# Transformer block: adaptive norms, attention and convolution mixer, two gated feed-forwards

A Trainium2 kernel in Tile, and a series of changes to it. Each change is traced through the code, then its result is given.

The kernel keeps activations feature-major in two 512-token blocks `L0` and `L1`, with a 256-token context block `CX`, and runs one feed-forward, a mixer of attention and convolution, and a second feed-forward. In the feed-forward, matrix operands are split into a high and a low F32R part, and each 128-deep product is three matmuls summed in PSUM. The feed-forward forms seven kinds of products (`KINDS`) over 11 pairs of hidden blocks: `phase_a` writes the gated results to the DRAM tiles `gq`, and `phase_b` reads them back through `prep_b`, which runs up to three steps ahead, against rows of `wo` loaded by `wblk`. Pair 0 is computed without the seven-product scheme, and the generator `pair0`, advanced by the side callbacks, derives its missing kinds. Tagged tiles share a fixed number of slots, and the framework derives every semaphore from the recorded accesses, those to DRAM tiles included.

## The inputs

The reference program's inputs, by name, type and shape:

~~~text
x: float32 [1, 1024, 1024]
c: float32 [1, 1024]
ctx: float32 [1, 256, 1024]
c_ctx: float32 [1024]
w_ada: float32 [1, 1024, 9216]
b_ada: float32 [1, 9216]
norm_ffn1: float32 [1, 1024]
w_ffn1_in: float32 [1, 1024, 5632]
w_ffn1_out: float32 [1, 2816, 1024]
norm_mix: float32 [1, 1024]
w_mix_in: float32 [1, 1024, 2304]
q_norm: float32 [1, 64]
k_norm: float32 [1, 64]
conv_w: float32 [1, 3, 512]
attn_out_norm: float32 [1, 512]
conv_out_norm: float32 [1, 512]
w_mix_out: float32 [1, 1024, 1024]
norm_ffn2: float32 [1, 1024]
w_ffn2_in: float32 [1, 1024, 5632]
w_ffn2_out: float32 [1, 2816, 1024]
final_norm: float32 [1024]
~~~

## The kernel

This version passes the check below. Parts that the changes do not touch are left out, as marked.

~~~python
from contextlib import ExitStack
import concourse.bass as bass
from concourse import mybir
from concourse._compat import with_exitstack
F32 = mybir.dt.float32
F32R = mybir.dt.float32r
AF = mybir.ActivationFunctionType
ALU = mybir.AluOpType
AX = mybir.AxisListType
P = 128
D = 1024
KD = D // P
SEQ = 1024
CTX = 256
DFF = 2816
NF = DFF // P
HD = 64
EPS = 1e-6
SCALE = HD ** -0.5
NKEY = SEQ + CTX
NKT = NKEY // P
@with_exitstack
# ... lines 23 to 39 left out
):
    nc = tc.nc
    pe, act, dve, sp = nc.tensor, nc.scalar, nc.vector, nc.sync
    base = ctx.enter_context(tc.tile_pool(name="base", bufs=1))
    wp = ctx.enter_context(tc.tile_pool(name="wp", bufs=1))
    tp = ctx.enter_context(tc.tile_pool(name="tp", bufs=1))
    def slot(tag, shape, dt, name):
        return base.tile(shape, dt, tag=tag, name=name)
    def t2(name, shape=None, dt=F32):
        return tp.tile(shape or [P, 512], dt, tag="t2", name=name, bufs=6)
    vec = base.tile([P, NVEC], F32, name="vec")
    sp.dma_start(vec, vec_d)
    cst = base.tile([P, 148], F32, name="cst")
# ... lines 53 to 56 left out
    small = base.tile([P, 3], F32, name="small")
# ... lines 58 to 60 left out
    onesr = base.tile([P, 1], F32R, name="onesr")
    oh = base.tile([P, 4, 4], F32R, name="oh")
# ... lines 63 to 65 left out
    cs = base.tile([P, 2, 8], F32, name="cs")
    mod = base.tile([P, 2, 9, 8], F32, name="mod")
    amod = base.tile([P, 2, 3, 8], F32, name="amod")
    def col(nm, i=0, n=1):
        return vec[:, OFF[nm] + i:OFF[nm] + i + n]
    xs_d = [tc.dram_tile([P, KD, 512], F32, name=f"xs{b}") for b in range(2)]
    psum = ctx.enter_context(tc.tile_pool(name="ps", bufs=1, space=bass.MemoryType.PSUM))
    psbufs = {"in": 4, "o": 3, "m": 1}
    def ps(tag, shape, name):
        return psum.tile(shape, F32, tag=tag, name=name, bufs=psbufs[tag])
    act.activation(cs.rearrange("p a b -> p (a b)"), col("c", 0, 16), AF.Silu)
    dve.tensor_scalar(qgain, col("qn"), SCALE, None, op0=ALU.mult)
    def raw(name):
        return wp.tile([P, 1024], F32, tag="raw", name=name, bufs=3)
# ... lines 80 to 106 left out
    def ada_steps(pairs):
        n = len(pairs)
        acc = wp.tile([P, n, 1024], F32, tag="wu", name="acc", bufs=5)
# ... lines 110 to 156 left out
    def xd(b, d):
        return b.x[d // 4][:, d % 4, :]
    def load_x(b, src, t0):
        v = src.rearrange("(d p) t -> p d t", p=P)
        for h in range(2):
            sp.dma_start(b.x[h], v[:, 4 * h:4 * h + 4, t0:t0 + b.N])
    def rstd_bcast(s, N, nfeat, name, tag="m", r=None):
        nt = N // P
        ss = ps(tag, [P, nt], "ss")
        for t in range(nt):
            pe.matmul(ss[:, t:t + 1], s[:, t * P:(t + 1) * P], ones1, start=True, stop=True)
        return rstd_rb(rstd_sd(ss, N, nfeat), N, tag, r)
    def rstd_sd(ss, N, nfeat):
        nt = N // P
        sd = tp.tile([P, nt], F32, tag="sd", name="sd", bufs=1)
        act.activation(sd, ss, AF.Sqrt, scale=1.0 / nfeat, bias=epst)
        rs = tp.tile([P, nt], F32, tag="rs", name="rs", bufs=2)
        dve.reciprocal(rs, sd)
        return rs
    def rstd_rb(rs, N, tag, r):
        nt = N // P
        rb = ps(tag, [P, N], "rb")
        for t in range(nt):
            pe.transpose(rb[:, t * P:(t + 1) * P], rs[:, t:t + 1].to_broadcast([P, P]), ident)
        if r is None:
            r = tp.tile([P, N], F32, tag="rbs", name="rbs", bufs=1)
        act.copy(r, rb)
        return r
    def sumsq(chunks, N):
        s = t2("ssum", [P, N])
        act.activation(s, chunks[0], AF.Square)
        for ch in chunks[1:]:
            q = t2("sq", [P, N])
            act.activation(q, ch, AF.Square)
            dve.tensor_tensor(s, s, q, op=ALU.add)
        return s
    def split_h(b, dt_name):
        hi = slot(b.htags[0], [P, KD, b.N], F32R, f"h{b.name}h")
        lo = slot(b.htags[1], [P, KD, b.N], F32R, f"h{b.name}l")
        return hi, lo
    def norm_stat_steps(b, r=None, tag="m", e=dve):
        N = b.N
# ... lines 199 to 207 left out
    def norm_chunk(b, which, d, keep=True):
        hi, lo = b.h
        t = t2("nt", [P, b.N]) if keep else xd(b, d)
        dve.scalar_tensor_tensor(t, xd(b, d), amod[:, b.j, which, d:d + 1], b.r, op0=ALU.mult, op1=ALU.mult)
        bias = mod[:, b.j, (0, 3, 6)[which], d:d + 1]
        act.activation(hi[:, d, :], t, AF.Identity, bias=bias)
        dve.scalar_tensor_tensor(lo[:, d, :], t, bias, hi[:, d, :].bitcast(F32), op0=ALU.add, op1=ALU.subtract)
    def norm_mod_steps(b, which, r=None):
        yield from norm_stat_steps(b, r)
# ... lines 217 to 223 left out
    def norm_mod(b, which):
        for _ in norm_mod_steps(b, which):
            pass
    pool = nc.gpsimd
    def wunit(src, shape3, name, side=False):
        r = raw("wr")
        rv = r.rearrange("p (a b) -> p a b", a=shape3) if shape3 else r
        sp.dma_start(rv, src)
        w = wp.tile([P, 2, 1024], F32R, tag="wu", name=name, bufs=5)
        act.copy(w[:, 0, :], r)
        if side:
            pool.scalar_tensor_tensor(w[:, 1, :], r, ones1, w[:, 0, :].bitcast(F32), op0=ALU.mult, op1=ALU.subtract)
        else:
            dve.tensor_tensor(w[:, 1, :], r, w[:, 0, :].bitcast(F32), op=ALU.subtract)
        return w
    def wcols(w_d, c0, name, side=False):
        return wunit(w_d[c0 // P], None, name, side)
    def wrows(w_d, r0, name):
        return wunit(w_d[r0:r0 + P, :], None, name)
# ... lines 243 to 255 left out
    POK = (5,)
    def adv(gen, n=1):
        for _ in range(n):
            if next(gen, "end") == "end":
                return False
        return True
    def split(t, hi, lo):
        act.copy(hi, t)
        dve.tensor_tensor(lo, t, hi.bitcast(F32), op=ALU.subtract)
    class KTiles:
        def __init__(self, f):
            self.f = f
        def __getitem__(self, key):
            return self.f(key[1])
    BANKS = ("in", "in", "in", "in", "o", "o", "o")
    nbank = [0]
    def bank(shape, name):
        nbank[0] += 1
        return ps(BANKS[(nbank[0] - 1) % 7], shape, name)
    KINDS = ("P1", "P6", "P7", "P2", "P5", "P3", "P4")
    class FFN:
        def __init__(self, n, wi, wo, gm, which, names, t4tag, b22tag):
            self.wi, self.wo, self.gm, self.which = wi, wo, gm, which
            self.t4tag, self.b22tag = t4tag, b22tag
            self.cx = "c" in names
            self.fs = [p + NF // 2 * h for p in range(NF // 2) for h in range(2)]
            self.gc = [tc.dram_tile([P, 2, 256], F32, name=f"g{n}c{i}") for i in range(NF // 2)] if self.cx else None
            self.g12 = tc.dram_tile([P, 512], F32, name=f"g{n}b12")
            self.gq = {k: [tc.dram_tile([P, 2, 512], F32, name=f"g{n}{k}{u}") for u in range(NF // 4 + 1)]
                       for k in KINDS}
            self.w = [dict() for _ in range(NF)]
        def load_one(self, f, n):
            self.w[f][n] = wcols(self.wi, self.fs[f] * P + (DFF if n == "u" else 0), "w" + n)
        def store(self, kind, p, t):
            sp.dma_start(self.gq[kind][p // 2][:, p % 2, :], t)
        def spill(self, f, b, t):
            if b is CX:
                sp.dma_start(self.gc[self.fs[f] // 2][:, self.fs[f] % 2, :], t)
            elif b is L0 and f % 2 == 0:
                sp.dma_start(self.g12, t)
            else:
                self.store("P3" if b is L0 else ("P1", "P2")[f % 2], f // 2, t)
        def pair0(self):
            t = {}
            for k in ("P1", "P5", "P2", "P3"):
                t[k] = t2("g0")
                sp.dma_start(t[k], self.g12 if k == "P5" else self.gq[k][0][:, 0, :])
            yield
            b11, b12, b21, b22 = t["P1"], t["P5"], t["P2"], t["P3"]
            t1 = t2("g0t")
            pool.tensor_tensor(t1, b12, b11, op=ALU.subtract)
            self.store("P5", 0, t1)
            pool.tensor_tensor(b12, b22, b12, op=ALU.subtract)
            self.store("P7", 0, b12)
            pool.tensor_tensor(b11, b12, b11, op=ALU.add)
            self.store("P6", 0, b11)
            pool.tensor_tensor(b21, b11, b21, op=ALU.subtract)
            self.store("P4", 0, b21)
            yield
        def gated(self, f, b, pg, pu):
            sg = t2("sg", [P, b.N])
            act.activation(sg, pg, AF.Silu)
            dve.tensor_tensor(sg, sg, pu, op=ALU.mult)
            self.spill(f, b, sg)
        def conv(self, f, b, tag="in"):
            pg = ps(tag, [P, b.N], "pg")
            proj(pg, self.w[f]["g"], b)
            pu = ps(tag, [P, b.N], "pu")
            proj(pu, self.w[f]["u"], b)
            self.gated(f, b, pg, pu)
        def conv_by_k(self, fs, b):
            units = [(f, n) for f in fs for n in ("g", "u")]
            pt = {u: ps("in", [P, 512], "pf") for u in units}
            hi, lo = b.h
            for d in range(KD):
                for f, n in units:
                    w = self.w[f][n]
                    wh = w[:, 0, d * P:(d + 1) * P]
                    wl = w[:, 1, d * P:(d + 1) * P]
# ... lines 335 to 337 left out
                yield
            for f in fs:
                self.gated(f, b, pt[f, "g"], pt[f, "u"])
        def split_l1(self):
            b12 = slot(self.t4tag, [P, 2, 4, 512], F32R, "b12")
            b22 = slot(self.b22tag, [P, 2, 4, 512], F32R, "b22")
            L1.h = tuple(KTiles(lambda k, i=i: b12[:, i, k] if k < 4 else b22[:, i, k - 4]) for i in range(2))
            hi, lo = L0.h
            self.B = {"11": lambda k: (hi[:, k, :], lo[:, k, :]), "21": lambda k: (hi[:, k + 4, :], lo[:, k + 4, :]),
                      "22": lambda k: (b22[:, 0, k], b22[:, 1, k])}
        def tsum_steps(self):
            sh = mod[:, 0, (0, 3, 6)[self.which], :]
            bd = tp.tile([P, 4], F32, tag="bd", name="bd", bufs=1)
            dve.tensor_tensor(bd, sh[:, 4:8], sh[:, 0:4], op=ALU.subtract)
            T1 = [tp.tile([P, 2, 2, 512], F32R, tag="hh", name="T1", bufs=2) for _ in range(2)]
            x0, x1 = L0.x, L1.x
            for k in range(4):
                t11, t21, t12, t22 = x0[0][:, k], x0[1][:, k], x1[0][:, k], x1[1][:, k]
                t = t2("t1f")
                dve.tensor_tensor(t, t12, t11, op=ALU.subtract)
                dve.scalar_tensor_tensor(t12, t22, bd[:, k:k + 1], t12, op0=ALU.add, op1=ALU.subtract)
                dve.scalar_tensor_tensor(t22, t22, sh[:, k + 4:k + 5], t, op0=ALU.add, op1=ALU.subtract)
                dve.scalar_tensor_tensor(t21, t21, sh[:, k + 4:k + 5], t22, op0=ALU.add, op1=ALU.subtract)
                split(t, T1[k // 2][:, k % 2, 0], T1[k // 2][:, k % 2, 1])
                yield
# ... lines 363 to 387 left out
        def load(self, f):
            self.raw = getattr(self, "raw", {})
            if f < NF:
                rg, ru = raw("wr"), raw("wr")
                sp.dma_start(rg, self.wi[self.fs[f]])
                sp.dma_start(ru, self.wi[self.fs[f] + NF])
                self.raw[f] = rg, ru
        def prep(self, f, piece):
            if f >= NF:
                return
            rg, ru = self.raw[f]
            w = self.w[f]
            def wu(n):
                w[n] = wp.tile([P, 2, 1024], F32R, tag="wu", name="w" + n, bufs=5)
                return w[n]
# ... lines 403 to 405 left out
            elif piece == "S":
                e = pool if f == 2 else dve
                for n in ("s1", "s2", "s4"):
                    w[n] = t2(n)
                e.tensor_tensor(w["s1"], ru[:, 0:512], ru[:, 512:1024], op=ALU.add)
                e.tensor_tensor(w["s2"], w["s1"], rg[:, 0:512], op=ALU.subtract)
                e.tensor_tensor(w["s4"], rg[:, 512:1024], w["s2"], op=ALU.subtract)
            elif piece == "sA":
                t = wu("sA")
                split(w["s2"], t[:, 0, 0:512], t[:, 1, 0:512])
                split(w["s1"], t[:, 0, 512:1024], t[:, 1, 512:1024])
            elif piece == "sB":
                t = wu("sB")
                s3 = t2("s3")
                dve.tensor_tensor(s3, rg[:, 0:512], ru[:, 0:512], op=ALU.subtract)
                split(s3, t[:, 0, 0:512], t[:, 1, 0:512])
                split(w["s4"], t[:, 0, 512:1024], t[:, 1, 512:1024])
# ... lines 423 to 426 left out
        def prod(self, pt, f, t, h, B, more=False):
            w = self.w[f][t]
            for k in range(4):
                c = 512 * h + k * P
                hi, lo = self.B[B](k)
                pe.matmul(pt, w[:, 0, c:c + P], hi, start=(k == 0 and not more), stop=False, skip_group_check=more)
                pe.matmul(pt, w[:, 0, c:c + P], lo, start=False, stop=False, skip_group_check=more)
                pe.matmul(pt, w[:, 1, c:c + P], hi, start=False, stop=(k == 3), skip_group_check=more)
        def phase_a(self, f0, side, sched, last):
# ... lines 436 to 439 left out
            for f in range(f0, NF):
                pi, h = divmod(f, 2)
                if f == f0:
                    g11, g12 = tp.tile([P, 512], F32, tag="rbs", name="e1f", bufs=1), ev[:, 0]
                elif h == 0:
                    g11, g12 = g12, g11
                e1, e2, e3 = (ev[:, 1], ev[:, 2], ev[:, 3]) if h else (g11, g12, ev[:, 3])
                for i, m in enumerate(order):
                    if m == "M1":
# ... lines 449 to 467 left out
                    elif m == "M4":
# ... lines 469 to 472 left out
                        if h:
                            self.store("P3", pi, e2)
                            pool.tensor_tensor(g12, e2, g12, op=ALU.subtract)
                            self.store("P7", pi, g12)
                            pool.tensor_tensor(g11, g12, g11, op=ALU.add)
                            self.store("P6", pi, g11)
                    elif m == "M3":
                        self.prod(p5, f, "sB", 1, "22", True)
# ... lines 481 to 500 left out
                    if i == len(order) - 1:
# ... lines 502 to 504 left out
                        if h:
                            pool.tensor_tensor(t, g11, e1, op=ALU.subtract)
                        else:
                            pool.tensor_tensor(t, g12, g11, op=ALU.subtract)
                        self.store("P4" if h else "P5", pi, t)
                        self.load(f + 2)
                    if f == NF - 1:
                        last(i)
                    side(f, i)
        def phase_b_init(self):
            nu = NF // 4 + 1
            self.steps = [("c", i) for i in range(NF if self.cx else 0)] + [(k, u) for k in KINDS for u in range(nu)]
            self.pw, self.pg = {}, {}
            self.nprep, self.ng = 0, 0
            self.grt, self.gst, self.late = None, [], False
            self.R = []
        def res(self, u):
            if not self.R:
                t = slot(L0.htags[0], [P, 4, 1024], F32, "res")
                self.R = [t[:, i] for i in range(4)]
            elif u == 4 and len(self.R) == 4:
                self.R.append(slot("XCa", [P, 1024], F32, "resb"))
            elif u == 5 and len(self.R) == 5:
                self.R.append(tp.tile([P, 512], F32, tag="rbs", name="resc", bufs=1))
            return self.R[u]
        def wblk(self, row, half, u, n):
            r = raw("wr")[:, 0:n]
            f0 = half * (NF // 2) + 2 * u
            sp.dma_start(r.rearrange("p (a c) -> p a c", c=512),
                         self.wo[f0 * P:f0 * P + n // 512 * P, 512 * row:512 * row + 512].rearrange(
                             "(a p) c -> p a c", p=P))
            return r
        def wprod(self, k, u, n):
            w = wp.tile([P, 2, 1024], F32R, tag="wu", name="wo", bufs=5)
            R = self.res(u)
            hi, lo = w[:, 0, 0:n], w[:, 1, 0:n]
            r = self.wblk(int(k in ("P6", "P7", "P4")), int(k in ("P6", "P7", "P4", "P2", "P3")), u, n)
            if k == "P1":
                rk = self.wblk(1, 0, u, n)
                pool.tensor_tensor(R, r, rk, op=ALU.subtract)
            elif k in ("P6", "P3"):
                dve.tensor_tensor(r, r, R, op=ALU.subtract)
            elif k == "P5":
                dve.tensor_tensor(r, r, R, op=ALU.add)
            split(R if k == "P7" else r, hi, lo)
            if k == "P7":
                pool.tensor_tensor(R, r, R, op=ALU.subtract)
            return w
        def prep_b(self, want):
            while self.nprep <= min(want, len(self.steps) - 1):
                s = self.nprep
                self.nprep += 1
                k, i = self.steps[s]
                if k == "c":
                    self.pw[s] = wrows(self.wo, i * P, "wo")
                    n, src = 512, self.gc[i // 2]
                else:
                    n = 1024 if i < NF // 4 else 512
                    self.pw[s] = self.wprod(k, i, n)
                    src = self.gq[k][i][:, 0:n // 512, :]
                if k != "c" or i % 2 == 0:
                    if self.grt is None or (k == "P4" and not self.late):
                        self.late = k == "P4"
                        self.grt = slot(self.t4tag if self.late else L0.htags[1], [P, 4, 1024], F32, "grt")
                    r = self.grt[:, self.ng % 4, 0:n]
                    sp.dma_start(r.rearrange("p (a c) -> p a c", c=256 if k == "c" else 512), src)
                    if self.ng < 2:
                        self.gst.append(tp.tile([P, 2, 1024], F32R, tag="hh", name="gst", bufs=2))
# ... lines 573 to 581 left out
        def evac(self, b, d, o, c=slice(0, None), gm=None):
            x = xd(b, d)[:, c]
            dve.scalar_tensor_tensor(x, o[:, c], mod[:, b.j, self.gm, d:d + 1] if gm is None else gm, x,
                                     op0=ALU.mult, op1=ALU.add)
        def phase_b(self, side, ahead=3):
            s = 0
            if self.cx:
                po = [bank([P, 2, 256], "po") for _ in range(4)]
                for i in range(NF):
                    self.prep_b(s + 2)
                    w, gt = self.pw.pop(s), self.pg[s]
                    for d in range(KD):
# ... lines 594 to 597 left out
                        pe.matmul(o, wh, lo, start=False, stop=False)
                        pe.matmul(o, wl, hi, start=False, stop=(i == NF - 1 and d % 2 == 1))
                    if i < NF - 1:
                        side("c", i)
                    s += 1
                for d in range(KD):
                    self.evac(CX, d, po[d // 2][:, d % 2])
                side("c", NF - 1)
            neg = tp.tile([P, 4], F32, tag="bd", name="neg", bufs=1)
            dve.tensor_scalar(neg, mod[:, 0, self.gm, 4:8], -1.0, None, op0=ALU.mult)
            nu = NF // 4 + 1
            def pairs(k, u, j, w, gt, c=None):
                na = 2 if u < nu - 1 else 1
                for a in range(na):
                    cc = slice(512 * a, 512 * a + 512) if c is None else slice(512 * a + c.start, 512 * a + c.stop)
                    hi, lo = (gt[:, e, cc] for e in range(2))
                    wh, wl = (w[:, e, 512 * a + j * P:512 * a + (j + 1) * P] for e in range(2))
                    o = po[j] if c is None else po[j][:, c]
                    st = fresh and u == 0 and a == 0
                    end = a == na - 1 and (u == nu - 1 or c is None and u == nu - nj - 1)
                    g = not fresh or c is not None
                    pe.matmul(o, wh, hi, start=st, stop=False, skip_group_check=g)
                    pe.matmul(o, wh, lo, start=False, stop=False, skip_group_check=g)
                    pe.matmul(o, wl, hi, start=False, stop=end, skip_group_check=g)
            for k in KINDS:
                fresh = k in ("P1", "P2", "P5", "P4")
                nj = 3 if k == "P4" and not self.cx else 0
                if fresh:
                    po = [bank([P, 512], "po") for _ in range(4)]
                for u in range(nu - nj):
                    self.prep_b(s + (2 if k == "P4" else ahead))
                    w, gt = self.pw.pop(s), self.pg[s]
                    for j in range(4):
# ... lines 631 to 645 left out
                for j in range(4):
                    if k in ("P1", "P2"):
                        self.evac(L1, j, po[j])
                    elif k in ("P6", "P3"):
                        self.evac(L0, j, po[j])
                    elif k in ("P7", "P5"):
                        self.evac(L0, 4 + j, po[j])
                        if k == "P7":
                            self.evac(L1, 4 + j, po[j])
                    else:
# ... lines 656 to 661 left out
    CX = mkblk("c", 256, 1, 1024, ("XCa", "XCb"), ("HC0", "HC1"))
    CX.xtags = ("XCa", "XCb")
    def x_slots(b):
        b.x = [slot(t, [P, 4, b.N], F32, f"x_{b.name}") for t in b.xtags]
    PTAG = "o"
    F1 = FFN(1, wi1_d, wo1_d, 2, 0, "01c", "A3", "A2")
    def head():
# ... lines 669 to 671 left out
        def load_ch(e, tags):
            if len(tags) == 1:
                t = slot(tags[0], [P, 2, 4, 512], F32, "ach")
                ch[e] = [t[:, 0], t[:, 1]]
            else:
                ch[e] = [tp.tile([P, 4, 512], F32, tag=t, name="ach", bufs=2) for t in tags]
            for i in range(2):
                sp.dma_start(ch[e][i].rearrange("p k c -> p (k c)"), ada01_d[2 * e + i])
# ... lines 680 to 716 left out
        def l1_norm(ds):
            for d in ds:
                norm_chunk(L1, 0, d, False)
        def cx_norm(ds):
            for d in ds:
                norm_chunk(CX, 0, d)
# ... lines 723 to 762 left out
        F1.load(3)
    def run(g):
        for _ in g:
            pass
    gens = [ada_steps([(0, m), (1, m)]) for m in (2, 3, 4)] + [ada_steps([(0, 5), (0, 6)]), ada_steps([(0, 7), (0, 8)])]
    SA = 0.55
    sacc = [0.0]
    def side_a(f, i):
        sacc[0] += SA
        while sacc[0] >= 1:
            sacc[0] -= 1
            while gens and not adv(gens[0]):
                gens.pop(0)
    def last_a(F):
        def last(i):
            n = 9 if F.cx else 7
            if i == n - 4:
                F.prep_b(0)
            elif i == n - 2:
                F.prep_b(1)
        return last
# ... lines 784 to 786 left out
    for g in gens:
        run(g)
    kst_cc = []
    SPLIT = (0, 1, 2, 3, 4, 5, 6, 7)
    RXE = 'act'
    SWE = True
    UNSPLIT = tuple(k for k in range(NKT) if k not in SPLIT)
    NVB = sum(k >= 8 for k in SPLIT)
    NVA = len(SPLIT) - NVB
    v_c = base.tile([P, NVB, 2, P + HD], F32R, name="v_c") if NVB else None
    v_f = base.tile([P, len(UNSPLIT), 2, P], F32, name="v_f") if UNSPLIT else None
    def v_of(k):
        n = SPLIT.index(k)
        if k >= 8:
            return v_c[:, n - NVA, :, 0:P], v_c[:, n - NVA, :, P:P + HD]
        return vt["hi"][:, n], vt["lo"][:, n]
    vt = {}
    def qk_raw(pt, N, gain, dst, ss):
        act.activation(dst, pt, AF.Identity, scale=gain)
        sq = t2("qsq", [P, N])
        act.activation(sq, pt, AF.Square)
        for t in range(N // P):
            pe.matmul(ss[:, t, :], sq[:, t * P:(t + 1) * P], blk2, start=True, stop=True)
    def qk_rs(ss, nt, name):
        n = nt * 2
        sd = tp.tile([P, 32], F32, tag="sd", name=name + "sd", bufs=1)
        act.activation(sd[:, 0:n], ss.rearrange("p a b -> p (a b)"), AF.Sqrt, scale=1.0 / HD, bias=epst)
        rs = tp.tile([P, 32], F32, tag="rs", name=name + "rs", bufs=2)
        dve.reciprocal(rs[:, 0:n], sd[:, 0:n])
        return rs[:, 0:n].rearrange("p (a b) -> p a b", b=2)
    def qk_scale_steps(g, N, rs, tabs, dst):
        nt = N // P
        if tabs is not None:
            ct, st = tabs
            sw = t2("qsw", [P, N])
            gp = g.rearrange("(a b) n -> a b n", b=2)
            wp_ = sw.rearrange("(a b) n -> a b n", b=2)
            sp.dma_start(wp_[:, 0, :], gp[:, 1, :])
            sp.dma_start(wp_[:, 1, :], gp[:, 0, :])
            yield
        rx = t2("rx", [P, nt, 2, HD])
# ... lines 828 to 831 left out
        else:
            pool.tensor_scalar(rx, rs.unsqueeze(3).to_broadcast([P, nt, 2, HD]), 1.0, 0.0, op0=ALU.mult, op1=ALU.add)
        yield
        if tabs is not None:
            dve.tensor_tensor(g, g, ct, op=ALU.mult)
            yield
            (pool if SWE else dve).tensor_tensor(sw, sw, st, op=ALU.mult)
            yield
            dve.tensor_tensor(g, g, sw, op=ALU.add)
# ... lines 841 to 846 left out
    def qk_scale(*a):
        for _ in qk_scale_steps(*a):
            pass
    def expand_k(kf, kst, c0, N):
        for g in range(2):
            src = kf[g * HD:(g + 1) * HD, :]
            hi0 = kst[g][g * HD:(g + 1) * HD, 0, c0:c0 + N]
            for r in range(2):
                act.copy(kst[g][r * HD:(r + 1) * HD, 0, c0:c0 + N], src)
            dve.tensor_tensor(kst[g][0:HD, 1, c0:c0 + N], src, hi0.bitcast(F32), op=ALU.subtract)
            act.activation(kst[g][HD:P, 1, c0:c0 + N], kf[0:HD, :], AF.Identity, scale=0.0, bias=negm[HD:P])
    def make_v(pt, N, k0):
# ... lines 859 to 865 left out
        for t in range(nt):
            k = k0 + t
            src = pv[:, t, :].rearrange("p (g d) -> p g d", g=2)
            if k in SPLIT:
                v, vl = v_of(k)
                act.copy(v[:, :, 0:HD], src)
                dve.tensor_tensor(vl, src, v[:, :, 0:HD].bitcast(F32), op=ALU.subtract)
            else:
                v = v_f[:, UNSPLIT.index(k)]
# ... lines 875 to 885 left out
        qk_raw(pt, CTX, col("kn"), kf, ss)
        qk_scale(kf, CTX, qk_rs(ss, 2, "kc"), None, kf)
        expand_k(kf, kst_c, 0, CTX)
        w = wcols(wmi_d, 640, "wv")
        pt = ps("in", [P, CTX], "pv")
        proj(pt, w, CX)
        make_v(pt, CTX, 8)
    def spill(b, i):
        for h in range(2):
            sp.dma_start(xs_d[i][:, 4 * h:4 * h + 4, :], b.x[h])
    def half_x(b, src, t0, h):
        v = src.rearrange("(d p) t -> p d t", p=P)
        sp.dma_start(b.x[h], v[:, 4 * h:4 * h + 4, t0:t0 + b.N])
    nc1 = [None]
    p0 = [None]
    def side_b1(k, i):
        if k == "c":
            if i == 0:
                t = slot(F1.t4tag, [P, 8, 256], F32, "x_c")
                CX.x = [t[:, 0:4, :], t[:, 4:8, :]]
                p0[0] = F1.pair0()
            adv(p0[0])
            if i in (0, 2):
                half_x(CX, ctxt_d, 0, i // 2)
            if i == 4:
                x_slots(L0)
            if i in (4, 8):
                half_x(L0, xt_d, 0, i // 8)
            if i == 12:
                x_slots(L1)
            if i in (12, 16):
                half_x(L1, xt_d, 512, i // 16)
        elif k in ("P1", "P6", "P7"):
            if k == "P1" and i == 0:
                nc1[0] = norm_mod_steps(CX, 1, t2("rcx", [P, 256]))
            adv(nc1[0])
            if k == "P7" and i == 5:
                run(nc1[0])
                ctx_kv()
        elif k == "P4":
            if i == 0:
                nc1[0] = norm_mod_steps(L0, 1)
            adv(nc1[0], 2)
            if i == 5:
                run(nc1[0])
                spill(L0, 0)
    F1.phase_b(side_b1)
# ... lines 933 to 948 left out
    def nextw(w_d, c0, ahead=None):
        n = len(wq)
        if ahead is None:
            i = nextw.i
            nextw.i += 1
            assert order[i][0] is w_d and order[i][1] == c0, (i, c0)
            last = i + PFN
        else:
            last = ahead
        while len(wq) <= min(last, len(order) - 1):
            d, c, sd = order[len(wq)]
            wq.append(wcols(d, c, "wm", bool(sd) and POOLW))
        if ahead is None:
            w, wq[i] = wq[i], None
            return w
    nextw.i = 0
    PFN = 1
    POOLK = ()
    CVA = (1, 2)
    PCJ = ()
    PCM = False
    MTJ = ()
    SQP = True
    SQ0 = False
    SSE = False
    POOLW = False
    POOLC = False
    def proj_steps(pt, w, b, ks=range(KD), ready=None):
        hi, lo = b.h
        for i, k in enumerate(ks):
            while ready is not None and k not in ready:
                yield "wait"
            wh = w[:, 0, k * P:(k + 1) * P]
# ... lines 982 to 996 left out
    def cu_proj(b, j):
        for _ in cu_steps(b, j):
            pass
    def b_proj(b, j):
        w = nextw(wmi_d, 768 + j * P)
        pb = ps("in", [P, 512], "pbb")
        proj(pb, w, b)
        return pb
    def conv_do(i, j, dst, e=None):
        e = e or dve
        t0 = 512 * i
        z = cu[j // 2][:, j % 2, :]
        if e is dve:
            e.tensor_scalar(dst, z[:, t0:t0 + 512], col("cw", j), None, op0=ALU.mult)
            for k in (1, 2):
# ... lines 1012 to 1023 left out
    def btabs(i):
        if i not in tabs:
            tabs[i] = slot("XCa", [P, 2, 512], F32, "tabs0") if i == 0 else x1b[:, 0:2]
            sp.dma_start(tabs[i], rope_d[:, :, 512 * i:512 * i + 512])
        return tabs[i][:, 0, :], tabs[i][:, 1, :]
    def k_proj(b, i, dst):
        w = nextw(wmi_d, 512)
        pt = ps("in", [P, 512], "pk")
        proj(pt, w, b)
        ss = ps("m", [P, 4, 2], "kss")
        qk_raw(pt, 512, col("kn"), dst, ss)
        qk_scale(dst, 512, qk_rs(ss, 4, "k"), btabs(i), dst)
    def v_proj(b, i):
        w = nextw(wmi_d, 640)
        pt = ps("in", [P, 512], "pv")
        proj(pt, w, b)
        make_v(pt, 512, 4 * i)
    def q_unit(b, t, qf, ss):
        w = nextw(wmi_d, t * P)
        pt = ps("in", [P, 512], "pq")
        yield from proj_steps(pt, w, b)
        qk_raw(pt, 512, qgain, qf[:, t, :], ss)
    def q_rope_steps(i, qf, rs, t):
        yield from qk_scale_steps(qf[:, t, :], 512, rs[:, 4 * t:4 * t + 4, :], btabs(i), qf[:, t, :])
    def expand_q_steps(qf, e, o):
        act.copy(e[0:HD], qf[0:HD])
        dve.tensor_tensor(e[HD:P], qf[0:HD], e[0:HD].bitcast(F32), op=ALU.subtract)
        yield
        act.copy(o[0:HD], qf[HD:P])
        act.copy(o[HD:P], qf[HD:P])
        dve.tensor_tensor(o[HD:P], qf[HD:P], o[HD:P].bitcast(F32), op=ALU.subtract)
        yield
    sT[0] = tp.tile([P, 4, 512], F32, tag="hh", name="sT0", bufs=2)
# ... lines 1057 to 1068 left out
    NVL = NVA * 2 * HD
    vlq = wp.tile([P, NVL + 1024], F32R, tag="wu", name="vlq", bufs=5)
# ... lines 1071 to 1076 left out
    def qsl(i, h):
        return qst[0][:, h, :] if i == 0 else qst[1][h // 4][:, h % 4, :]
    def qgrp(i, g, qc):
        if i == 0:
            return qst[0][:, 4 * g:4 * g + 4, qc:qc + P]
        return qst[1][g][:, :, qc:qc + P]
    def q0_t(t):
        yield from q_rope_steps(0, q0, rs0, t)
        yield from expand_q_steps(q0[:, t, :], qsl(0, 2 * t), qsl(0, 2 * t + 1))
    def run(g):
        for _ in g:
            pass
    def conv_steps(j):
# ... lines 1090 to 1093 left out
        if sT[1] is None:
            sT[1] = tp.tile([P, 4, 512], F32, tag="hh", name="sT1", bufs=2)
# ... lines 1096 to 1109 left out
    ssq = tp.tile([P, 16, 2], F32, tag="ssq", name="ssq", bufs=1)
# ... lines 1111 to 1149 left out
    KTS = ((0, 1, 2), (3, 4), (5, 6, 7), (8, 9))
    def smax(qt, g, h, c, mx):
        i, qc = qt // 4, (qt % 4) * P
        n = 512 if c < 2 else CTX
        t = ps("in", [P, n], "s_")
        ks = kst[g][:, 0, c * 512:(c + 1) * 512] if c < 2 else kst_cc[g][:, 0, :]
        pe.matmul(t, qsl(i, 4 * g + h)[:, qc:qc + P], ks, start=True, stop=True)
        dve.tensor_reduce(mx[:, h, c:c + 1], t, axis=AX.X, op=ALU.max)
    def smax_end(gi, qt, g, mx):
        i, qc = qt // 4, (qt % 4) * P
        m4 = tp.tile([P, 4], F32, tag="m4", name="m4", bufs=2)
# ... lines 1161 to 1202 left out
    def asum(i):
        if i == 0:
            return kf[1]
        if not kg:
            kg.append(slot("XCa", [P, 2, 512], F32, "kg"))
        return kg[0][:, 1]
# ... lines 1209 to 1235 left out
    def pv_step():
        gi, kt, hl = pvq.pop(0)
        if kt == 0:
            pvt[gi] = ps("in", [P, 512], "pvo")
        tp_v(gi % 2, pvt[gi], kt, hl)
        if kt == NKT - 1:
            ends.append(attn_end(gi // 2, gi % 2, pvt[gi]))
    def back(gi, qm):
        for kt in range(NKT):
            pvq.append((gi, kt, st_exp(gi // 2, gi % 2, qm, kt)))
            if len(pvq) > LAG:
                pv_step()
            yield
    LAG = 3
    ends = []
    EKT = (1, 2, 4, 5, 8, 9)
    FPS = (2, 1, 1, 2, 2, 1, 0, 1, 2, 1)
    FR0, FD0 = (2.0, 1.3)
    FRG = (1.0, 1.0, 1.0, 1.1, 1.1, 1.0, 1.0, 0.8, 0.8, 0.8, 0.8, 0.8, 0.8, 0.7, 0.7, 0.7)
    FDG = (0.5, 0.5, 1.1, 0.9, 0.9, 1.1, 1.3, 0.8, 0.8, 0.8, 0.8, 0.8, 0.8, 0.8, 0.4, 0.4)
    def sq_steps(src, s, e=dve):
        act.activation(s, src[:, 0, :], AF.Square)
        for j in range(1, 4):
            q = t2("sq")
            act.activation(q, src[:, j, :], AF.Square)
            e.tensor_tensor(s, s, q, op=ALU.add)
            yield
    def rstd_steps(ss_, tag="m"):
# ... lines 1264 to 1268 left out
        sd = tp.tile([P, 32], F32, tag="sd", name="sdm", bufs=1)
        act.activation(sd[:, 0:n], ss, AF.Sqrt, scale=1.0 / 512, bias=epst)
        rs = tp.tile([P, 32], F32, tag="rs", name="rsm", bufs=2)
# ... lines 1272 to 1279 left out
    def mt_steps(src, nm, r, out):
        for j in range(4):
            t = t2("mt")
            dve.scalar_tensor_tensor(t, src[:, j, :], col(nm, j), r, op0=ALU.mult, op1=ALU.mult)
            split(t, *out(j))
            yield
    def gate_norm(src, s):
        yield from sq_steps(src, s, pool if SQ0 else dve)
        yield from rstd_steps([s])
        for j in range(4):
            dve.scalar_tensor_tensor(src[:, j, :], src[:, j, :], col("cn", j), s, op0=ALU.mult, op1=ALU.mult)
            yield
    def gate_split(src, out):
        for j in range(4):
            split(src[:, j, :], *out(4 + j))
            yield
    class Chunks:
        def __init__(self, tiles):
            self.tiles = tiles
        def __getitem__(self, key):
            n = KD // len(self.tiles)
            return self.tiles[key[1] // n][:, key[1] % n]
    def reload(b, i, tags):
        b.x = [slot(t, [P, 4, 512], F32, f"x_{b.name}") for t in tags]
        for h in range(2):
            sp.dma_start(b.x[h], xs_d[i][:, 4 * h:4 * h + 4, :])
    MKS = (4, 5, 6, 7, 0, 1, 2, 3)
# ... lines 1307 to 1321 left out
        def out(j):
            return mh[:, j, :], ml[:, j, :]
# ... lines 1324 to 1338 left out
    MHG = 3
    mhk = set()
    def front(gi):
        qt, g = gi // 2, gi % 2
        mx = tp.tile([P, 4, 3], F32, tag="mx", name="mx", bufs=2)
# ... lines 1344 to 1349 left out
    def fronts():
        for gi in range(1, 16):
            if gi in (8, 9):
                while f"q1{gi - 8}" not in flag:
                    fill(fp, 1)
                    fill(fd, 1)
            yield from front(gi)
    qms_l = []
    qms = vlq[:, NVL:].rearrange("p (s h q) -> p s h q", s=2, h=4)
    pbuf = wp.tile([P, 4, 512], F32R, tag="wu", name="pbuf", bufs=5)
    pn = [0]
    CY = 4
    rcs = tp.tile([P, 2, P], F32, tag="rbs", name="rcs", bufs=1)
# ... lines 1363 to 1365 left out
    def fill(g, n):
        accs[g] += n
        while accs[g] >= 1:
            accs[g] -= 1
            v = next(g, "end")
            if v in ("wait", "end"):
                accs[g] = 0
                return v
# ... lines 1374 to 1377 left out
    LEAD = 3
# ... lines 1379 to 1400 left out
    def out1(j):
        return mh1[:, j, :], ml1[:, j, :]
    def norm_a1():
        yield from rstd_steps([kg[0][:, 1]])
        yield from gate_split(sT[1], out1)
        yield from mt_steps(aT[1], "an", kg[0][:, 1], out1)
    gm = norm_a1()
    while fill(fp, 4) != "end":
        adv(gm)
    run(gm)
    L1.xtags = ("X1a", "X0b")
    L0.xtags = ("X0a", "X1b")
# ... lines 1413 to 1415 left out
    def spill_h(b, i, h):
        sp.dma_start(xs_d[i][:, 4 * h:4 * h + 4, :], b.x[h])
    def norm2_steps(b):
        yield from norm_stat_steps(b)
        yield
        if b is L0:
            b.h = split_h(b, "h")
        else:
# ... lines 1424 to 1430 left out
    for d in range(KD):
        for _ in mix_out(L1, d):
            pass
        adv(gn, 2)
        if d % 4 == 3:
            spill_h(L1, 1, d // 4)
# ... lines 1437 to 1440 left out
    F2.load_one(1, "g")
    adv(gn, 99)
    F2.load_one(1, "u")
    g1 = norm2_steps(L1)
    F2.conv(0, L0)
    adv(g1, 5)
    F2.conv(1, L0)
    run(g1)
    F2.load(2)
    ts = F2.tsum_steps()
    for i, _ in enumerate(F2.conv_by_k((0, 1), L1)):
        adv(ts)
        if i == 5:
            F2.prep(2, "gA")
            F2.prep(2, "S")
    for piece in ("sA", "sB", "uA"):
        F2.prep(2, piece)
    run(ts)
    F2.load(3)
    F2.phase_b_init()
    F2.phase_a(2, lambda f, i: None, {0: ("gA",), 1: ("S",), 2: ("sA",), 4: ("sB",), 6: ("uA",)}, last_a(F2))
    ov = out_d.rearrange("(d p) t -> p d t", p=P)
    def final_steps(b):
        s = t2("fsum")
        act.activation(s, xd(b, 0), AF.Square)
        for d in range(1, 4):
# ... lines 1467 to 1469 left out
            yield
        nh = 1 if b is L0 else 2
        n = 512 // nh
        s4 = s
        for hf in range(nh):
# ... lines 1475 to 1494 left out
            for h in range(2):
                ot = wp.tile([P, 4, n], F32, tag="wu", name="ot", bufs=5)
                for d in range(4):
                    dd = 4 * h + d
                    xv = xd(b, dd)[:, c]
                    if d == 3:
                        act.activation(ot[:, d, :], xv, AF.Identity, scale=col("fin", dd))
                        pool.tensor_tensor(ot[:, d, :], ot[:, d, :], r, op=ALU.mult)
                    else:
                        dve.scalar_tensor_tensor(ot[:, d, :], xv, col("fin", dd), r, op0=ALU.mult, op1=ALU.mult)
                    if d % 2:
                        sp.dma_start(ov[:, 4 * h + d - 1:4 * h + d + 1, b.t0 + hf * n:b.t0 + hf * n + n],
                                     ot[:, d - 1:d + 1, :])
                    yield
    ready = {"0": 0, "1": 0}
    fg = {}
    def xs_half(b, i, h):
        sp.dma_start(b.x[h], xs_d[i][:, 4 * h:4 * h + 4, :])
    def side_b2(k, i):
        if k == "P1":
            if i == 0:
                p0[0] = F2.pair0()
                x_slots(L1)
                xs_half(L1, 1, 0)
            run(p0[0])
            if i == 2:
                x_slots(L0)
                xs_half(L0, 0, 0)
            if i == 4:
                xs_half(L0, 0, 1)
        if k == "P6" and i == 0:
            xs_half(L1, 1, 1)
        if k == "P2" and i == 5:
            fg["1"] = final_steps(L1)
            adv(fg["1"], 4)
        if k == "P3" and i == 5:
            fg["0"] = final_steps(L0)
            ready["0"] = 8
        if k == "P4":
            if i >= 3:
                ready["1"] = i - 2
            adv(fg["0"], 5)
            if i == 3:
                run(fg["0"])
            adv(fg["1"], 2)
    F2.phase_b(side_b2)
    for k in ("0", "1"):
        run(fg[k])
_VEC = (("c", 16), ("b", 72), ("nf1", 8), ("nmix", 8), ("nf2", 8), ("fin", 8), ("an", 4), ("cn", 4), ("cw", 12),
        ("qn", 1), ("kn", 1))
OFF = {}
NVEC = 0
# ... lines 1547 to 1549 left out
def _constants():
# ... lines 1551 to 1560 left out
    t = np.arange(SEQ)
    row = (t // 64).astype(np.float32)
    colu = (t % 64).astype(np.float32)
    ang = np.concatenate([row[:, None] * inv, colu[:, None] * inv], axis=-1)
    cos, sin = np.cos(ang), np.sin(ang)
    rope = np.zeros((P, 2, SEQ), np.float32)
# ... lines 1567 to 1571 left out
def _build(arrays):
# ... lines 1573 to 1576 left out
    args = [nc.dram_tensor(n, a.shape, mybir.dt.from_np(a.dtype), kind="ExternalInput").ap()
            for n, a in arrays.items()]
    out = nc.dram_tensor("out_0_dram", (D, SEQ), F32, kind="ExternalOutput").ap()
# ... lines 1580 to 1585 left out
    def cols(a):
        return np.asarray(a).reshape(-1, P).T
    def units(w):
        k, n = w.shape
        return np.ascontiguousarray(w.reshape(k // P, P, n // P, P).transpose(2, 1, 0, 3)).reshape(n // P, P, k)
# ... lines 1591 to 1608 left out
def kernel(**inputs):
    import numpy as np
    from concourse.bass_utils import run_bass_kernel_spmd as run
    arrays = _arrays(inputs)
    nc = _build(arrays)
    r = run(nc, [arrays], core_ids=[0])
    return np.ascontiguousarray(r.results[0]["out_0_dram"].reshape(D, SEQ).T).reshape(1, SEQ, D)
~~~

## The check

Each version is built for the chip and then run in the instruction-level simulator with its race detector on. The run must end, and the outputs must be finite and agree with the reference within bounds. A version can fail by a data race (a PSUM bank conflict among them), a semaphore race, a deadlock, NaN or inf, wrong values, a read of memory that it has not written, or a refusal by the build. The simulator fills memory that was never written with NaN and refuses most reads of bytes that still belong to an earlier tile. Tile gives a tile its slot at its first write; tiles of one tag take their slots in the order in which the code first writes them, while other ready work may be reordered; a deadlock over slots is found when the kernel is built.

## Change 1, to the kernel above

~~~diff
--- before.py
+++ after.py
@@ -299,7 +299,8 @@
             t = {}
             for k in ("P1", "P5", "P2", "P3"):
                 t[k] = t2("g0")
-                sp.dma_start(t[k], self.g12 if k == "P5" else self.gq[k][0][:, 0, :])
+                sp.dma_start(t[k], self.g12 if k == "P5" else self.gq[k][NF // 4][:, 0, :])
+            yield
             yield
             b11, b12, b21, b22 = t["P1"], t["P5"], t["P2"], t["P3"]
             t1 = t2("g0t")
~~~

`pair0` now loads its `P1`, `P2` and `P3` tiles from index `NF // 4` of `self.gq[k]` rather than index 0, and yields once more before computing. Two things are to be checked: whether the `gq` slot that `pair0` reads is the one to which `spill` and `store` wrote pair 0, and whether its stores are issued before `prep_b` reads those slots.

For pair 0 `spill` runs with `f` 0 and 1, so `f // 2` is 0. `L1` goes to `P1` and `P2`, `L0` with `f` 1 goes to `P3`, and `L0` with `f` 0 goes to `self.g12`. `store` places p = 0 in tile 0, half 0. `NF` is 22, so `NF // 4` is 5, and tile 5, half 0 belongs to p = 10: `self.store("P3", pi, e2)` fills it for `pi` 10 at `f` 21. `pair0` therefore combines pair 0's `g12` with another pair's `P1`, `P2` and `P3`.

The extra yield moves the stores to the third pass, `c` trip 2 in `side_b1`, while `P6` tile 0 is step 28, prepared at `s` 25. `side_b2` still exhausts the generator at `P1`, `i` 0. The order holds.

`pool.tensor_tensor(b12, b22, b12, op=ALU.subtract)` is now pair 10 minus pair 0, and `self.store("P7", 0, b12)` puts it against `R`, which `wprod` built from `wo` block 0, pair 0's row. `P5`, `P6` and `P4` carry the same mixture, so `evac` adds wrong sums to the blocks.

Verdict: it gives wrong values.

Result: the version gave wrong values.

~~~text
output 0 (1, 1024, 1024): relative error 9.319e-01 (under 2e-2 is asked for); farthest at (0, 929, 843): 6.636496067047119 for -2.111870288848877
~~~

## Change 2, to the kernel above

~~~diff
--- before.py
+++ after.py
@@ -278,7 +278,7 @@
             self.wi, self.wo, self.gm, self.which = wi, wo, gm, which
             self.t4tag, self.b22tag = t4tag, b22tag
             self.cx = "c" in names
-            self.fs = [p + NF // 2 * h for p in range(NF // 2) for h in range(2)]
+            self.fs = [(p - 1) % (NF // 2) + NF // 2 * h for p in range(NF // 2) for h in range(2)]
             self.gc = [tc.dram_tile([P, 2, 256], F32, name=f"g{n}c{i}") for i in range(NF // 2)] if self.cx else None
             self.g12 = tc.dram_tile([P, 512], F32, name=f"g{n}b12")
             self.gq = {k: [tc.dram_tile([P, 2, 512], F32, name=f"g{n}{k}{u}") for u in range(NF // 4 + 1)]
@@ -287,6 +287,7 @@
         def load_one(self, f, n):
             self.w[f][n] = wcols(self.wi, self.fs[f] * P + (DFF if n == "u" else 0), "w" + n)
         def store(self, kind, p, t):
+            p = (p - 1) % (NF // 2)
             sp.dma_start(self.gq[kind][p // 2][:, p % 2, :], t)
         def spill(self, f, b, t):
             if b is CX:
@@ -299,7 +300,8 @@
             t = {}
             for k in ("P1", "P5", "P2", "P3"):
                 t[k] = t2("g0")
-                sp.dma_start(t[k], self.g12 if k == "P5" else self.gq[k][0][:, 0, :])
+                sp.dma_start(t[k], self.g12 if k == "P5" else self.gq[k][NF // 4][:, 0, :])
+            yield
             yield
             b11, b12, b21, b22 = t["P1"], t["P5"], t["P2"], t["P3"]
             t1 = t2("g0t")
@@ -527,8 +529,8 @@
             elif u == 5 and len(self.R) == 5:
                 self.R.append(tp.tile([P, 512], F32, tag="rbs", name="resc", bufs=1))
             return self.R[u]
-        def wblk(self, row, half, u, n):
-            r = raw("wr")[:, 0:n]
+        def wblk(self, row, half, u, n, r=None):
+            r = raw("wr")[:, 0:n] if r is None else r[:, 0:n]
             f0 = half * (NF // 2) + 2 * u
             sp.dma_start(r.rearrange("p (a c) -> p a c", c=512),
                          self.wo[f0 * P:f0 * P + n // 512 * P, 512 * row:512 * row + 512].rearrange(
@@ -540,8 +542,8 @@
             hi, lo = w[:, 0, 0:n], w[:, 1, 0:n]
             r = self.wblk(int(k in ("P6", "P7", "P4")), int(k in ("P6", "P7", "P4", "P2", "P3")), u, n)
             if k == "P1":
-                rk = self.wblk(1, 0, u, n)
-                pool.tensor_tensor(R, r, rk, op=ALU.subtract)
+                self.wblk(1, 0, u, n, R)
+                pool.tensor_tensor(R, r, R, op=ALU.subtract)
             elif k in ("P6", "P3"):
                 dve.tensor_tensor(r, r, R, op=ALU.subtract)
             elif k == "P5":
@@ -904,7 +906,8 @@
                 t = slot(F1.t4tag, [P, 8, 256], F32, "x_c")
                 CX.x = [t[:, 0:4, :], t[:, 4:8, :]]
                 p0[0] = F1.pair0()
-            adv(p0[0])
+            if i % 2:
+                adv(p0[0])
             if i in (0, 2):
                 half_x(CX, ctxt_d, 0, i // 2)
             if i == 4:
@@ -1516,7 +1519,9 @@
                 p0[0] = F2.pair0()
                 x_slots(L1)
                 xs_half(L1, 1, 0)
-            run(p0[0])
+            adv(p0[0])
+            if i == 5:
+                run(p0[0])
             if i == 2:
                 x_slots(L0)
                 xs_half(L0, 0, 0)
~~~

The change rotates the pair order in `fs` and `store`, points `pair0` at slot `NF // 4`, spreads its steps, and loads the second `P1` block straight into `R`. Two things are to be checked: whether `fs`, `store`, `pair0` and `wblk` agree on each pair's slot, and whether the DMA into `R` can wait for the slot of `L0.htags[0]` without blocking work that frees it.

`fs` gives pair p the blocks (p - 1) % 11 and 11 more, so `f` 0 and 1 are blocks 10 and 21. `store` maps pair 0 to 10, which is tile 5, half 0; `pair0` loads tile `NF // 4` = 5, half 0; `wblk` at `u` 5 takes block 10 or 21. `gc` is indexed by `self.fs[f]` itself. Every slot meets its own `wo` rows. The third pass stores, at `c` trip 5 or `P1` call 2; `P6` tile 5 is step 33 or 11, prepared at `s` 30 or 8.

`res(0)` opens a tile in `L0.htags[0]`, one slot, held before by `L0`'s high part. In the first feed-forward, step 22 is prepared at `s` 20, after `phase_a`. In the second, `last` calls `prep_b(0)` at `i` 3 of `f` 21, with products still to come. Their weights were loaded by `load(21)` at `f` 19, and `load` does nothing for `f` 22 and above, so no operand waits behind the DMA into `R`. The matmuls finish and free the slot. `pool.tensor_tensor(R, r, R, op=ALU.subtract)` yields the same difference as before.

Verdict: it passes the check.

Result: the version passed the check.

## Change 3, on top of change 2

~~~diff
--- before.py
+++ after.py
@@ -300,8 +300,7 @@
             t = {}
             for k in ("P1", "P5", "P2", "P3"):
                 t[k] = t2("g0")
-                sp.dma_start(t[k], self.g12 if k == "P5" else self.gq[k][NF // 4][:, 0, :])
-            yield
+                sp.dma_start(t[k], self.g12 if k == "P5" else self.gq[k][0][:, 0, :])
             yield
             b11, b12, b21, b22 = t["P1"], t["P5"], t["P2"], t["P3"]
             t1 = t2("g0t")
~~~

`pair0` now loads `P1`, `P2` and `P3` from index 0 of `self.gq[k]` instead of index `NF // 4`, and one of its two yields after the loads is removed. Two things are to be checked: whether its stores still precede the `prep_b` reads of the same slots, and whether the loaded slots hold the same pair as `g12` under the rotated `store`.

With one yield after the loads, the second pass of `pair0` computes and stores. `side_b1` advances at odd `i`, so that is `c` trip 3; `side_b2` advances once per call, so it is `P1` with `i` 1. The rotated `store` sends pair 0 to 10, tile 5, half 0. For `P6` that tile is step 33 or step 11, prepared three steps ahead at `s` 30 or 8. The stores come well before these reads.

Pair 0's inputs were written by `spill` through `store` with p = 0, which becomes (0 - 1) % 11 = 10: tile 5, half 0 for `P1`, `P2` and `P3`. `self.g12` holds pair 0 directly. The new load takes `self.gq[k][0][:, 0, :]`, slot 0, which the same map gives to pair 1; `self.store("P3", pi, e2)` with `pi` 1 lands there.

So `b11`, `b21` and `b22` are pair 1 and `b12` is pair 0. `pool.tensor_tensor(t1, b12, b11, op=ALU.subtract)` and the three operations after it mix hidden block 10 with 0 and 11. The mixtures go to slot 10 of `P5`, `P7`, `P6` and `P4`, meet weights from `wo` blocks 10, 21 or both, and give finite but wrong outputs.

Verdict: it gives wrong values.

Result: the version gave wrong values.

~~~text
output 0 (1, 1024, 1024): relative error 9.284e-01 (under 2e-2 is asked for); farthest at (0, 1020, 540): -3.051405668258667 for 5.245330333709717
~~~

## Change 4, on top of change 2

~~~diff
--- before.py
+++ after.py
@@ -306,13 +306,13 @@
             b11, b12, b21, b22 = t["P1"], t["P5"], t["P2"], t["P3"]
             t1 = t2("g0t")
             pool.tensor_tensor(t1, b12, b11, op=ALU.subtract)
-            self.store("P5", 0, t1)
             pool.tensor_tensor(b12, b22, b12, op=ALU.subtract)
-            self.store("P7", 0, b12)
+            yield
             pool.tensor_tensor(b11, b12, b11, op=ALU.add)
-            self.store("P6", 0, b11)
             pool.tensor_tensor(b21, b11, b21, op=ALU.subtract)
-            self.store("P4", 0, b21)
+            yield
+            for k, v in (("P5", t1), ("P7", b12), ("P6", b11), ("P4", b21)):
+                self.store(k, 0, v)
             yield
         def gated(self, f, b, pg, pu):
             sg = t2("sg", [P, b.N])
~~~

`pair0` now does its four pool operations in two steps separated by yields, and issues all four stores together in a last step. Two things are to be checked: whether `side_b1` and `side_b2` advance it far enough that every store precedes the `prep_b` read of its slot, and whether the `g0` and `g0t` tiles still hold the intended values when stored.

`pair0` now needs five passes: the loads, the bare yield, `t1` and `b12`, then `b11` and `b21`, then the four stores. `side_b1` advances at odd `i`, so the passes fall on `c` trips 1, 3, 5, 7 and 9 of 22. `side_b2` advances once per `P1` call, so the stores come at `i` 4. `store` turns pair 0 into 10, tile 5. For `P6`, the first of the four kinds in `KINDS`, tile 5 is step 33 after 22 `c` steps, or step 11 without them; `prep_b` with `ahead` 3 reaches them at `s` 30 and `s` 8. Both lie after trip 9 and after `P1` call 4.

The operations keep their order: `t1` from the old `b12` and `b11`, then `b12`, then `b11` from the new `b12`, then `b21` from the new `b11`. Each stored tile is written once after its load, or once in all for `t1`, so a later store sees the same value. The five tiles fit the six `t2` slots, and each keeps its slot until its last read. The printed side work up to those stores writes no `t2` tile.

Verdict: it passes the check.

Result: the version passed the check.

## Change 5, to the kernel above

~~~diff
--- before.py
+++ after.py
@@ -527,8 +527,8 @@
             elif u == 5 and len(self.R) == 5:
                 self.R.append(tp.tile([P, 512], F32, tag="rbs", name="resc", bufs=1))
             return self.R[u]
-        def wblk(self, row, half, u, n):
-            r = raw("wr")[:, 0:n]
+        def wblk(self, row, half, u, n, r=None):
+            r = raw("wr")[:, 0:n] if r is None else r[:, 0:n]
             f0 = half * (NF // 2) + 2 * u
             sp.dma_start(r.rearrange("p (a c) -> p a c", c=512),
                          self.wo[f0 * P:f0 * P + n // 512 * P, 512 * row:512 * row + 512].rearrange(
@@ -904,7 +904,8 @@
                 t = slot(F1.t4tag, [P, 8, 256], F32, "x_c")
                 CX.x = [t[:, 0:4, :], t[:, 4:8, :]]
                 p0[0] = F1.pair0()
-            adv(p0[0])
+            if i % 2:
+                adv(p0[0])
             if i in (0, 2):
                 half_x(CX, ctxt_d, 0, i // 2)
             if i == 4:
@@ -1516,7 +1517,9 @@
                 p0[0] = F2.pair0()
                 x_slots(L1)
                 xs_half(L1, 1, 0)
-            run(p0[0])
+            adv(p0[0])
+            if i == 5:
+                run(p0[0])
             if i == 2:
                 x_slots(L0)
                 xs_half(L0, 0, 0)
~~~

`wblk` gains an optional destination `r` that no caller passes, `side_b1` advances `pair0` only at odd `i`, and `side_b2` advances it once per step, finishing at `i == 5`. Two things are to be checked: whether `pair0` stores `P6` slot 0 before `prep_b`, running ahead, loads it, and whether the `t2` tiles held across steps leave slots for later `t2` writers.

`pair0` loads in its first pass and computes and stores in its second. `side_b1` makes these at `c` trips 1 and 3. `side_b2` makes them at `P1` with `i` 0 and 1; the calls after that, up to `i` 5, find no work left, which `adv` and `run` both accept. `P6` tile 0 is step 28 after 22 `c` steps and 6 `P1` steps, or step 6 without the `c` steps. `prep_b(s + ahead)` with `ahead` 3 reaches it at `s` 25 or `s` 3. At `s` 1 it reaches step 4, so the store to slot 0 is recorded before the load, which waits for it through the DRAM tile.

Four `g0` tiles and one `g0t` fill five of the six `t2` slots, each held until its tile's last read. Around the passes the printed side work is `half_x`, `x_slots` and `xs_half`, which use other tags. The next `t2` tiles created there are `t2("rcx", [P, 256])` at `P1` of the first feed-forward and `t2("fsum")` at `P2`, `i` 5, of the second, both later than the stores.

Every call of `wblk` leaves `r` as None, so it still takes `raw("wr")[:, 0:n]`.

Verdict: it passes the check.

Result: the version passed the check.

## Change 6, to the kernel above

~~~diff
--- before.py
+++ after.py
@@ -304,13 +304,13 @@
             b11, b12, b21, b22 = t["P1"], t["P5"], t["P2"], t["P3"]
             t1 = t2("g0t")
             pool.tensor_tensor(t1, b12, b11, op=ALU.subtract)
-            self.store("P5", 0, t1)
             pool.tensor_tensor(b12, b22, b12, op=ALU.subtract)
-            self.store("P7", 0, b12)
+            yield
             pool.tensor_tensor(b11, b12, b11, op=ALU.add)
-            self.store("P6", 0, b11)
             pool.tensor_tensor(b21, b11, b21, op=ALU.subtract)
-            self.store("P4", 0, b21)
+            yield
+            for k, v in (("P5", t1), ("P7", b12), ("P6", b11), ("P4", b21)):
+                self.store(k, 0, v)
             yield
         def gated(self, f, b, pg, pu):
             sg = t2("sg", [P, b.N])
~~~

`pair0` now splits its four pool operations over two steps and moves its four stores into a final step after them. Two things are to be checked: whether `t1`, `b12`, `b11` and `b21` are unchanged between their computation and the delayed stores, and whether `adv` in `side_b1` and `run` in `side_b2` reach those stores before `prep_b` loads slot 0 of `gq`.

The first operation writes `t1` from the loaded `b12` and `b11`. The second replaces `b12`, the third replaces `b11` using the new `b12`, and the fourth replaces `b21` using the new `b11`. None of the four is written again before `for k, v in (("P5", t1), ("P7", b12), ("P6", b11), ("P4", b21)):` sends them out, so each store carries the value it carried when it stood beside its operation. The five tiles stay within the six `t2` slots and keep them until their last reads.

The passes are now loads, two operations, two operations, stores. `side_b1` calls `adv(p0[0])` on every `c` trip, so the stores fall on trip 3 of 22. `P6` tile 0 is step 28 there, reached by `prep_b(s + ahead)` with `ahead` 3 at `s` 25. `side_b2` calls `run(p0[0])` at `P1` with `i` 0, which goes through all four passes at once; without `c` steps `P6` tile 0 is step 6, reached at `s` 3. `P7`, `P5` and `P4` come later in `KINDS`. Each load therefore follows its store in the trace and waits on it through the DRAM tile.

Verdict: it passes the check.

Result: the version passed the check.
